# A change to a kernel

A Trainium2 kernel in raw Bass. Each change is traced through the code before it is run; then its result is given, and at the end why.

## The inputs

From the reference program:

~~~python
D_MODEL = 2048
BATCH = 1
SEQ = 256
DEPTH = 1
RET_HEADS = 8
RET_QK_DIM = 128
RET_V_DIM = 256
RET_QK_WIDTH = RET_HEADS * RET_QK_DIM
RET_V_WIDTH = RET_HEADS * RET_V_DIM
RET_CHUNK = 128
ROPE_BASE = 10000.0
S5_GROUP = 16
S5_WIDTH = D_MODEL // 2
S5_GROUPS = S5_WIDTH // S5_GROUP
S5_STATE = 64
DT_MIN = 1e-3
DT_MAX = 1e-1
D_FF = -(-8 * D_MODEL // (3 * 256)) * 256
NORM_EPS = 1e-6
GN_EPS = 1e-5
IN_SIZES = (RET_QK_WIDTH, RET_QK_WIDTH, RET_V_WIDTH, RET_V_WIDTH, S5_WIDTH, D_MODEL, D_MODEL)
IN_WIDTH = sum(IN_SIZES)
IN_SPLITS = tuple(int(s) for s in np.cumsum(IN_SIZES)[:-1])
BRANCH_WIDTH = D_MODEL // 2
N_BRANCH = 3
ATTN_HEAD_DIM = 128
ATTN_HEADS = BRANCH_WIDTH // ATTN_HEAD_DIM
ATTN_WIDTH = ATTN_HEADS * ATTN_HEAD_DIM
MOBA_BLOCK = 256
MOBA_TOPK = 3
QUERY_CHUNK = 64
GLA_HEADS = 4
GLA_VAL_DIM = BRANCH_WIDTH // GLA_HEADS
GLA_KEY_DIM = GLA_VAL_DIM // 2
GLA_KEY_WIDTH = GLA_HEADS * GLA_KEY_DIM
GLA_VAL_WIDTH = GLA_HEADS * GLA_VAL_DIM
CONV_K = 3
def setup_inputs(seed=0):
    out = dict(first_inputs(seed))
    for name, value in second_inputs(seed + 1).items():
        if name != "x":
            out[name + "_2"] = value
    return out
def setup_inputs(seed=0):
    import zlib
    import numpy as np
    out = dict(_drawn_inputs(seed))
    spreads = {}
    factors = {'ssm_a_re': 64.0,
     'norm1_w_2': 3.236,
     'gla_b_2': 8.0,
     'gla_norm_w_2': 40.344,
     'norm2_w_2': 16.528,
     'final_norm_w_2': 8.537}
    for name, (base, spread) in spreads.items():
        noise = np.random.default_rng([zlib.crc32(name.encode()), seed]).standard_normal(out[name].shape)
        drawn = base * np.exp(spread * noise) if base else spread * noise
        out[name] = __import__('jax').numpy.asarray(drawn.astype(out[name].dtype))
    for name, factor in factors.items():
        out[name] = (out[name] * factor).astype(out[name].dtype)
    return out
~~~

## The kernel

This version passes the check below. Parts that the changes do not touch are left out, as marked.

~~~python
from contextlib import ExitStack
import concourse.bass as bass
from concourse import mybir
F32 = mybir.dt.float32
F32R = mybir.dt.float32r
I32 = mybir.dt.int32
ALU = mybir.AluOpType
ACT = mybir.ActivationFunctionType
AX_X = mybir.AxisListType.X
P = 128
T = 256
D = 2048
KT = D // P
# ... lines 14 to 33 left out
SLOTS = 4
# ... lines 35 to 111 left out
class Own:
    def __init__(self, eng, sem):
        self.eng, self.sem, self.base, self.per, self.g, self.k, self.shift = eng, sem, 0, 0, 0, 0, 0
# ... lines 115 to 121 left out
    def mark(self, ins):
        ins.then_inc(self.sem, 1)
        self.k += 1
        return self.g * self.per + (self.base + self.k - self.shift)
    def step(self, ins):
        self.eng.wait_ge(self.sem, self.mark(ins))
# ... lines 128 to 131 left out
def program(nc, dram, out):
    stored, ph = schedule(), stages()
    with ExitStack() as ctx:
        def sb(stack, name, shape, dt=F32):
            return stack.enter_context(nc.sbuf_tensor(name, shape, dt))
        def sem(name):
            return ctx.enter_context(nc.semaphore(name))
# ... lines 139 to 169 left out
        with ExitStack() as block1:
            c_act = sb(block1, "c_act", [P, D])
            with ExitStack() as mixer:
                log_g = sb(mixer, "log_g_sb", [P, HEADS])
                wv = [[], []]
                with ExitStack() as shared:
                    wv[0] = [sb(shared, f"wv_a{n}", [P, 4, 4, P]) for n in range(4)]
# ... lines 177 to 186 left out
                with ExitStack() as shared:
                    wv[1] += [sb(shared, f"wv_b{n}", [P, 4, 4, P]) for n in range(2)]
# ... lines 189 to 196 left out
                with ExitStack() as shared:
                    wv[1].append(sb(shared, "wv_b2", [P, 4, 4, P]))
# ... lines 199 to 212 left out
                with ExitStack() as shared:
                    wv[1].append(sb(shared, "wv_b3", [P, 4, 4, P]))
# ... lines 215 to 234 left out
                    s5_round = sb(before, "s5_round", [P, 2, S5_TILES, RAMP])
                with ExitStack() as after:
                    y1 = sb(after, "y1", [P, KT, T])
            with ExitStack() as ffn:
                f1 = sb(ffn, "ffn1_split", [P, FF, 2 * T], F32R)
                f1_a = [sb(ffn, f"ffn1_a{i}", [P, T]) for i in range(2)]
                f1_b = [sb(ffn, f"ffn1_b{i}", [P, T]) for i in range(2)]
                f1_t = [sb(ffn, f"ffn1_t{i}", [P, T]) for i in range(2)]
        with ExitStack() as block2:
            with ExitStack() as mixer:
                o_att = sb(mixer, "o_att_split", [P, HEADS, 2 * T], F32R)
                o_gla = sb(mixer, "o_gla_split", [P, GLA_HEADS, 2, 2 * T], F32R)
                with ExitStack() as early:
                    ago = sb(early, "ago_sb", [P, 2, T])
                    slopes = sb(early, "slopes_sb", [P, HEADS])
                    causal = sb(early, "causal_sb", [P, 2, P], I32)
                    carry = sb(early, "carry_sb", [P, T])
                    gla_up = sb(early, "gla_up_sb", [RANK, 512])
                    gla_b = sb(early, "gla_b_sb", [P, GLA_HEADS])
                    gla_norm = sb(early, "gla_norm_sb", [P, 2])
                    gla_ad = sb(early, "gla_ad", [RANK, T])
                    ex = sb(early, "ex", [P, 2, T])
                    pre = sb(early, "pre", [P, 2, T])
                    ex_t = sb(early, "ex_t", [P, 384])
                    av_n = sb(early, "av_n", [P, 2, P])
                    sm = sb(early, "sm", [P, 4, 2])
                    with ExitStack() as first:
                        with ExitStack() as shared:
                            wa_raw = sb(shared, "wa_raw", [P, KT, RANK])
                        wa_lo = sb(first, "wa_lo", [P, KT, RANK], F32R)
                        wa_hi = sb(first, "wa_hi", [P, KT, RANK], F32R)
                    a_last = sb(early, "a_last", [P, GLA_HEADS, GLA_CHUNKS])
                y_conv = sb(mixer, "y_conv_split", [P, HALF, 2 * T], F32R)
                with ExitStack() as early:
                    log_a = sb(early, "log_a", [P, GLA_HEADS, T])
                    a_in = sb(early, "a_in", [P, GLA_HEADS, T])
                    a_out = sb(early, "a_out", [P, GLA_HEADS, T])
                    a_end = sb(early, "a_end", [P, GLA_HEADS, T])
                t0 = sb(mixer, "merge0", [P, KT, T])
                conv_w = sb(mixer, "conv_w_sb", [P, HALF, 3])
                with ExitStack() as early:
                    gq = sb(early, "gq", [P, T])
                    gk = sb(early, "gk", [P, T])
                    gv_t = sb(early, "gv_t", [P, 2, T])
                    gr_t = sb(early, "gr_t", [P, 2, T])
                    gr_act = sb(early, "gr_act", [P, 2, T])
                    q_in = [sb(early, f"q_in{i}", [P, T]) for i in range(2)]
                    k_in = sb(early, "k_in", [P, T])
                    k_dec = sb(early, "k_dec", [P, T])
                    gv_n = sb(early, "gv_n", [P, 2, T])
                    k_dec_n = sb(early, "k_dec_n", [P, 3, P])
                    intra = sb(early, "intra", [P, 2, P])
                    state = [sb(early, f"state{i}", [P, T]) for i in range(3)]
                    go = sb(early, "go", [P, 2, T])
                    go_sq = sb(early, "go_sq", [P, 2, T])
                    go_std = sb(early, "go_std", [P, T])
                    go_rstd = sb(early, "go_rstd", [P, T])
                    att_q = [sb(early, f"att_q{i}", [P, T]) for i in range(2)]
                    att_k = [sb(early, f"att_k{i}", [P, T]) for i in range(2)]
                    att_v = [sb(early, f"att_v{i}", [P, T]) for i in range(2)]
                with ExitStack() as late:
                    mixed = sb(late, "mixed_split", [P, KT, 2 * T], F32R)
                    with ExitStack() as conv:
                        cb = sb(conv, "conv_b", [P, T])
                        cc = sb(conv, "conv_c", [P, T])
                        cu = sb(conv, "conv_u", [P, T])
                        cp = sb(conv, "conv_p", [P, T + 2])
                        cy = sb(conv, "conv_y", [P, T])
                    mg = [sb(late, f"mg{i}", [P, T]) for i in range(2)]
                    br = [sb(late, f"br{i}", [P, T]) for i in range(3)]
                    y_out = sb(late, "y_out", [P, T])
            with ExitStack() as ffn:
                f2 = sb(ffn, "ffn2_split", [P, FF, 2 * T], F32R)
                f2_a = [sb(ffn, f"ffn2_a{i}", [P, T]) for i in range(2)]
                f2_b = [sb(ffn, f"ffn2_b{i}", [P, T]) for i in range(2)]
                f2_t = [sb(ffn, f"ffn2_t{i}", [P, T]) for i in range(2)]
                y_down = sb(ffn, "y_down", [P, T])
        def bank(name):
            return ctx.enter_context(nc.psum_tensor(name, [P, 2 * T], F32))
        acc = [bank("acc0"), bank("acc1")]
# ... lines 315 to 321 stand in the diff
        slot_free = [sem(f"slot_free{s}") for s in range(SLOTS)]
        hi_done, lo_done = sem("hi_done"), sem("lo_done")
        evac_done, sum_done = sem("evac_done"), sem("sum_done")
        c_in, x_in, bias_in, start_in, late_in = (sem(n) for n in ("c_in", "x_in", "bias_in", "start_in", "late_in"))
        ones_set, part_done = sem("ones_set"), sem("part_done")
        c_tanh = sem("c_tanh")
        sq_done, std_done = sem("sq_done"), sem("std_done")
        sq_used = sem("sq_used")
        n_done, n_hi, h_done = sem("n_done"), sem("n_hi"), sem("h_done")
        dve_own, act_own, pool_own = sem("dve_own"), sem("act_own"), sem("pool_own")
        s5_trig, s5_params = sem("s5_trig"), sem("s5_params")
        s5_b_in = [sem(f"s5_b_in{i}") for i in range(2)]
        s5_c_in = [sem(f"s5_c_in{i}") for i in range(2)]
        z_done, z_used = sem("z_done"), sem("z_used")
        s5_turned, s5_angle, s5_waves, s5_cos, s5_sine = (
            sem(n) for n in ("s5_turned", "s5_angle", "s5_waves", "s5_cos", "s5_sine"))
        s5_c_done, s5_scanned, scan_done, y_part = (
            sem(n) for n in ("s5_c_done", "s5_scanned", "scan_done", "y_part"))
        s5_y_done, s5_sq, s5_in, s5_tanh, s5_m, s5_hi, s5_done = (
            sem(n) for n in ("s5_y_done", "s5_sq", "s5_in", "s5_tanh", "s5_m", "s5_hi", "s5_done"))
        R = {n: sem("ret_" + n) for n in ("qk", "rope", "g", "decay", "scored", "masked", "gated", "summed", "var",
                                          "std", "scale", "normed", "back", "tanh", "out", "hi", "done")}
        A = {n: sem("att_" + n) for n in ("turned", "scored", "v_n", "max", "exp", "p", "p_turned", "p_t", "summed",
                                          "hi", "done")}
        B = {n: sem("gla_" + n) for n in ("qk", "turned", "scored", "v_n", "intra", "kv", "s1", "states", "summed", "o",
                                          "var", "std", "tanh", "out", "hi", "done")}
        B0 = {n: sem("gate_" + n) for n in ("hi", "lo", "down", "half", "ad", "z", "zb", "abs", "ln", "log", "cum", "decays", "norm", "zero")}
        mm_done, mm_hi, mm_split = sem("mm_done"), sem("mm_hi"), sem("mm_split")
        m_done = sem("m_done")
        f_scaled = sem("f_scaled")
        f_tanh, f_done, f_hi, f_split = sem("f_tanh"), sem("f_done"), sem("f_hi"), sem("f_split")
        cv_done, cv_hi, cv_split = sem("cv_done"), sem("cv_hi"), sem("cv_split")
        t0_done, mt_done, mx_done, mx_hi, mx_split = (sem(n) for n in ("t0_done", "mt_done", "mx_done", "mx_hi", "mx_split"))
        y_done = sem("y_done")
        out_ready, out_sent = sem("out_ready"), sem("out_sent")
        aside_in, aside_free = [[sem(f"aside_{n}{k}") for k in range(2)] for n in ("in", "free")]
        early_rows = [aside_y, aside_r]
        aside = {"glu": [aside_u, aside_s], "out1": [aside_u, aside_s], "down1": aside_d}
        aside_after = {"glu": (s5_done, HALF), "down1": (sum_done, ph["ffb"].out_count(ph["ffb"].iters - 1, 7))}
        block = ctx.enter_context(nc.Block())
        def opening(g):
            return isinstance(g, int) and g == 0
        def some(n):
            return not isinstance(n, int) or n > 0
        def gate_of(g, i):
            return first_gates[:, i, 0:T] if opening(g) else gate[:]
        def bodies(eng, p, first=0, last=0):
            for g in range(first):
                yield g
            if p.iters - last == first + 1:
                yield first
            elif p.iters - last > first:
                with eng.Fori(first, p.iters - last) as g:
                    yield g
            for g in range(p.iters - last, p.iters):
                yield g
        S5_Z = [0, 2, 4, 6]
        S5_Y = [4, 6, 8, 10]
        WAVES_AT = [6, 1]
        S5_FIRST = {"heads": 0, "ret": 4}
        S5_TAIL = [m - len(ph["ret"].tiles) for m in S5_Y if m >= len(ph["ret"].tiles)]
        def s5_due(name, g, m, lead=0):
            n = len(ph[name].tiles)
            due = []
            for i, at in enumerate(S5_Y):
                back = (at - lead) // n
                if (at - lead) % n == m and not (back and name == "heads" and opening(g)):
                    due.append((i, 4 * (S5_FIRST[name] - back) + i))
            return due
        GLU_OPENING = [(0, b) for b in (0, 1, 3, 4, 6, 7, 9, 2, 10, 5)] + [
            (1, 0), (0, 8), (1, 1), (0, 11), (1, 3), (1, 4), (1, 2), (1, 6), (1, 7), (1, 5), (1, 9), (1, 10), (1, 8), (1, 11)]
        HEAD_BLOCKS = [n for n, (kind, _) in enumerate(stored["heads"].blocks) if kind == W]
        HEAD_ROWS = [n for n, (kind, _) in enumerate(stored["heads"].blocks) if kind == ADA]
        U_ROWS = [n for n, (kind, _) in enumerate(stored["u"].blocks) if kind == ADA]
        V_BLOCK = (HEAD_BLOCKS[2], HEAD_BLOCKS[8])
        HEAD_BLOCKS = [HEAD_BLOCKS[n] for n in (0, 1, 4, 5, 6, 7, 10, 11)]
        EARLY_ROWS = [row for g in range(2) for row in (("u", g, U_ROWS[0]), ("u", g, U_ROWS[1]),
                                                        ("heads", 2 * g, HEAD_ROWS[4]), ("heads", 2 * g + 1, HEAD_ROWS[4]))]
        EARLY_ROWS += [("heads", 0, HEAD_ROWS[n]) for n in range(4)]
        ret_flat = ret[:].rearrange("p h j c -> p (h j) c")
        gla_flat = o_gla[:].rearrange("p h j c -> p (h j) c")
        @block.sync
        def _(sp):
            sp.dma_start(c_act[:], dram["c_rows"]).then_inc(c_in, 16)
            for n in range(2):
                at = slice(8 * n, 8 * n + 8)
                sp.dma_start(x[:, at, :], dram["x_t"][:, at, :]).then_inc(x_first[n], 16)
            def row_words(name, g, block):
                at = stored[name].offsets[block]
                return dram["w_" + name][g, at:at + KT * P * P].rearrange("(p c) -> p c", p=P)
            def modulation_rows(k):
                for j, row in enumerate((k, KT + k)):
                    slot = 2 * (k % 2) + j
                    if k >= 2:
# ... lines 416 to 437 stand in the diff
                sp.dma_start(raw[m % SLOTS][:].rearrange("p k c -> p (k c)"), src).then_inc(raw_in[m % SLOTS], 16)
            def early_row(n):
                name, g, block = EARLY_ROWS[n]
                if n >= 2:
                    sp.wait_ge(aside_free[n % 2], n // 2)
                else:
                    sp.wait_ge(v_done, len(v_banks))
                sp.dma_start(early_rows[n % 2][:], row_words(name, g, block)).then_inc(aside_in[n % 2], 16)
            rows = iter(range(len(EARLY_ROWS)))
            for g in range(ph["u"].iters):
                for m in range(4):
                    weight(ph["u"], g, m, row_words("u", g, m))
                    if g > 0:
                        early_row(next(rows))
                if g == 0:
                    early_row(next(rows))
                    early_row(next(rows))
            for g in bodies(sp, ph["heads"], first=1):
                for m in range(8):
                    weight(ph["heads"], g, m, row_words("heads", g, HEAD_BLOCKS[m]))
                    if opening(g) and m not in (5, 7):
                        early_row(next(rows))
                    elif not opening(g) and m == 2:
                        sp.wait_ge(aside_free[0], g + (len(EARLY_ROWS) // 2 - 1))
                        sp.dma_start(early_rows[0][:], row_words("heads", g, HEAD_ROWS[0])).then_inc(aside_in[0], 16)
            for g in bodies(sp, ph["ret"], first=2):
                for m in range(8):
                    weight(ph["ret"], g, m, row_words("ret", g, m))
                    if not opening(g) and m in (1, 4, 7):
                        n = (1, 4, 7).index(m)
                        if n == 0:
                            sp.wait_ge(s5_done, HALF // 2)
                        if not isinstance(g, int) or n:
                            sp.wait_ge(late_row_free, 3 * g + (n - 3))
                        sp.dma_start(aside_z[:], row_words("heads", g, HEAD_ROWS[1 + n])).then_inc(late_row_in, 16)
            for name, p in ph.items():
                if name in ("ada", "u", "heads", "ret"):
                    continue
                if name == "out1":
                    sp.wait_ge(s5_done, HALF)
                    sp.dma_start(x[:], dram["x_t"]).then_inc(x_in, 16)
                for g in bodies(sp, p, first=2 if name == "glu" else name == "att"):
                    if name == "glu" and isinstance(g, int) and g == 1:
                        continue
                    for g, at in GLU_OPENING if name == "glu" and opening(g) else [(g, at) for at in range(len(p.blocks))]:
                        (kind, n), offset = p.blocks[at], p.offsets[at]
                        m, i = p.weights_until(at), p.asides_until(at)
                        src = dram["w_" + name][g, offset:offset + n * P * P].rearrange("(p c) -> p c", p=P)
                        if name == "att" and opening(g) and m == SLOTS:
                            sp.wait_ge(std_done, 4)
                            for dst, late in ((wa_raw, "gla_down"), (ago, "ago"), (slopes, "slopes"), (causal, "chunk_causal"),
                                              (carry, "chunk_carry"), (gla_up, "gla_up"), (gla_b, "gla_b"),
                                              (gla_norm, "gla_norm"), (conv_w, "conv_w")):
                                sp.dma_start(dst[:], dram[late]).then_inc(late_in, 16)
                        if kind == W:
                            sp.wait_ge(slot_free[m % SLOTS], p.uses(g, m) - 1)
                            sp.dma_start(raw[m % SLOTS][:, 0:n, :].rearrange("p k c -> p (k c)"),
                                         src).then_inc(raw_in[m % SLOTS], 16)
                        else:
                            count = p.aside_count(g, i)
                            if name in aside_after:
                                sp.wait_ge(*aside_after[name])
                            k = i % p.beside
                            if not isinstance(count, int) or count > 1:
                                sp.wait_ge(aside_free[k], count - 1)
                            sp.dma_start(aside[name][k][:], src).then_inc(aside_in[k], 16)
            for kt in range(0, KT, 2):
                sp.wait_ge(out_ready, kt + 2)
                sp.dma_start(out[kt:kt + 2].rearrange("k p t -> p k t"), x[:, kt:kt + 2, :]).then_inc(out_sent, 16)
            sp.wait_ge(out_sent, 16 * KT // 2)
        @block.tensor
        def _(pe):
            mm = nc.tensor.matmul
            def products(p, dst, s, t, moving, k, start, stop):
                if p.thirds:
                    mm(dst[:, 0:T], hi[s][:, t, :], moving[:, k, 0:T], start=start, stop=False)
                    mm(dst[:, 0:T], hi[s][:, t, :], moving[:, k, T:], start=False, stop=False)
                    return mm(dst[:, 0:T], lo[s][:, t, :], moving[:, k, 0:T], start=False, stop=stop)
                mm(dst[:], hi[s][:, t, :], moving[:, k, :], start=start, stop=False, skip_group_check=True)
                return mm(dst[:, T:], lo[s][:, t, :], moving[:, k, 0:T], start=False, stop=stop, skip_group_check=True)
            def product(p, g, o, pieces, last=None):
                count = p.out_count(g, o)
                dst = acc[o % 2]
                if not p.thirds and o < 2:
                    pe.wait_ge(evac_done, p.thirds_before - 1 + o)
                if not isinstance(count, int) or count > 2:
                    pe.wait_ge(evac_done if p.thirds else sum_done, count - 2)
                for i, (m, t0, n, moving, k0) in enumerate(pieces):
                    whole, s = p.tiles_of(m), m % SLOTS
                    if t0 == 0:
                        pe.wait_ge(lo_done, p.weight_count(g, m))
                    for t in range(n):
                        end = i == len(pieces) - 1 and t == n - 1
                        if last and i == len(pieces) - 1 and t == n - last[2]:
                            pe.wait_ge(*last[0:2])
                        ins = products(p, dst, s, t0 + t, moving, k0 + t, i == 0 and t == 0, end)
                    if t0 + n == whole:
                        ins.then_inc(slot_free[s], 1)
                    elif i == len(pieces) - 1:
                        ins.then_inc(part_done, 1)
            def opening_pair(p, ready):
                pe.wait_ge(lo_done, p.weight_count(0, 1))
                if p.thirds_before:
                    pe.wait_ge(evac_done, p.thirds_before)
                if p.first_out:
                    pe.wait_ge(evac_done if p.thirds else sum_done, p.first_out)
                for t in range(KT):
                    pe.wait_ge(h_done, ready + t + 1)
                    for o in range(2):
                        ins = products(p, acc[o], o, t, h, t, t == 0, t == KT - 1)
                        if t == KT - 1:
                            ins.then_inc(slot_free[o], 1)
            def add_squares(stage):
                if stage:
                    pe.wait_ge(std_done, stage)
                for kt in range(KT):
                    pe.wait_ge(sq_done, KT * stage + kt + 1)
                    mm(p_norm[:, 0:T], ones[:], tile[kt % 2][:], start=kt == 0, stop=kt == KT - 1).then_inc(sq_used, 1)
            def add_features(stage):
                pe.wait_ge(sq_used, KT * (stage + 1) - 1)
                mm(p_norm[:, 0:T], ones[:], sq_sum[:], start=True, stop=False)
                pe.wait_ge(sq_done, KT * (stage + 1))
                mm(p_norm[:, 0:T], ones[:], tile[1][:], start=False, stop=True).then_inc(sq_used, 1)
            def s5_steps(name, g, m, tail=False):
                base = 4 * S5_FIRST[name]
                for i, tile in s5_due(name, g, m):
                    ut = g + tile // 4
                    pe.wait_ge(s5_c_done, 4 * g + (tile + 1))
                    pe.wait_ge(scan_done, 4 * g + (tile + 1))
                    if i == 0 and not (isinstance(ut, int) and ut == 0):
                        pe.wait_ge(s5_y_done, ut)
                    for c in range(2):
                        ins = mm(p_y[:, 0:T], s5_c[i % 2][:, c, :], s5_x[i % 2][:, 1 - c, :], start=i == 0 and c == 0,
                                 stop=i == 3 and c == 1)
                    ins.then_inc(y_part, 1)
                if not tail and m in S5_Z:
                    i = S5_Z.index(m)
                    before = 4 * g + (base + i)
                    pe.wait_ge(s5_b_in[i % 2], 32 * g + 16 * (base // 2 + i // 2 + 1))
                    if not (isinstance(before, int) and before == 0):
                        pe.wait_ge(z_used, before)
                    for c in range(2):
                        ins = mm(p_z[:, c * T:(c + 1) * T], s5_b[i % 2][:, c, :], u[:, g + S5_FIRST[name], :],
                                 start=True, stop=True)
                    ins.then_inc(z_done, 1)
            pe.wait_ge(ones_set, 2)
            pe.wait_ge(start_in, 16 * 7)
            add_squares(0)
            def heads_values():
# ... lines 587 to 595 stand in the diff
                            if k == KT - 1:
                                ins.then_inc(v_done, 1)
                    if k < KT - 1:
                        ins.then_inc(v_step, 1)
            heads_values()
            p = ph["u"]
            pe.wait_ge(v_evac, 2)
            opening_pair(p, 0)
            for g in range(p.iters):
                for o in range(2 if g == 0 else 0, 4):
                    product(p, g, o, [(o, 0, 16, h, 0)])
            def ret_scores(n):
                pe.wait_ge(R["rope"], n)
                mm(p_score[:, 0:T], qk_rot[:, 1, 0:P], qk_rot[:, 0, :], start=True, stop=True)
                mm(p_score[:, T:T + P], qk_rot[:, 1, P:T], qk_rot[:, 0, P:T], start=True, stop=True).then_inc(R["scored"], 1)
            def ret_values(n, head):
                pe.wait_ge(R["masked"], n)
                mm(p_o[:, 0:T], scores[:, 0:P], v_heads[:, head, 0, :], start=True, stop=True)
                mm(p_o[:, T:], scores[:, P:T], v_heads[:, head, 0, :], start=True, stop=False)
                mm(p_o[:, T:], scores[:, T:T + P], v_heads[:, head, 1, :], start=False, stop=True).then_inc(R["summed"], 1)
            def ret_back(n):
                pe.wait_ge(R["normed"], n)
                for j in range(2):
                    for s in range(2):
                        ins = nc.tensor.transpose(p_norm[:, j * T + s * P:j * T + (s + 1) * P],
                                                  o_t[:, s, j * P:(j + 1) * P], ident[:])
                ins.then_inc(R["back"], 1)
            def head_product(p, g, m, n):
                i, r = divmod(m, 4)
                if r == 0:
                    pe.wait_ge(*((R["qk"], n) if some(n) else (evac_done, ph["u"].outs * ph["u"].iters - 1)))
                elif r == 2:
                    pe.wait_ge(*((R["g"], n) if some(n) else (evac_done, ph["u"].outs * ph["u"].iters)))
                pe.wait_ge(lo_done, p.weight_count(g, m))
                s, half = m % SLOTS, slice(r % 2 * T, (r % 2 + 1) * T)
                for t in range(KT):
                    ins = products(p, acc[r // 2][:, half], s, t, h, t, t == 0, t == KT - 1)
                ins.then_inc(slot_free[s], 1)
            p = ph["heads"]
            pe.wait_ge(v_evac, 8)
            pe.wait_ge(s5_trig, 1)
            for g in bodies(pe, p, first=1):
                for m in range(8):
                    i, r = divmod(m, 4)
                    n = 2 * g + i
                    head_product(p, g, m, n)
                    if r == 0 and some(n):
                        ret_values(n, n - 1)
                    elif r == 3:
                        ret_scores(n + 1)
                        if some(n):
                            ret_back(n)
                    s5_steps("heads", g, m)
            p = ph["ret"]
            pe.wait_ge(R["qk"], HEADS)
            pe.wait_ge(R["g"], HEADS)
            for g in bodies(pe, p, first=1):
                for m in range(8):
                    last = None
                    if opening(g) and m == 4:
                        pe.wait_ge(R["done"], HEADS - 1)
                        last = (R["done"], HEADS, 2)
                    product(p, g, m, [(m, 0, 16, ret_flat if m >= 4 else h, 0)], last)
                    if opening(g) and m == 0:
                        ret_values(HEADS, HEADS - 1)
                    elif opening(g) and m == 2:
                        ret_back(HEADS)
                    s5_steps("ret", g, m)
            p = ph["glu"]
            for g in bodies(pe, p, first=1):
                if opening(g):
                    for m in range(4):
                        product(p, g, m, [(m, 0, 16, h, 0)])
                        if m in S5_TAIL:
                            s5_steps("ret", ph["ret"].iters, m, tail=True)
                    pe.wait_ge(s5_done, HALF)
                    for i in range(4):
                        for c in range(2):
                            product(p, g, 4 + 2 * i + c, [(4 + i, 8 * c, 8, y_ssm, 0)])
                else:
# ... lines 676 to 737 left out
            for g in bodies(pe, p, first=1):
                for m in range(12):
                    i, r = divmod(m, 3)
# ... lines 741 to 763 left out
            def gla_states(g, i, n, par):
                pe.wait_ge(B["v_n"], n)
                for c, dst in enumerate((p_y[:, 0:T], p_y[:, T:], p_z[:, T:])):
                    ins = mm(dst, k_dec_n[:, c, :], gv_n[:, c // 2, :], start=True, stop=True)
# ... lines 768 to 785 left out
            for g in bodies(pe, p, first=1):
                for m in range(12):
                    i, r = divmod(m, 6)
# ... lines 789 to 826 left out
        def _(act):
# ... lines 828 to 834 left out
            def product_done(p, g, m, part=None):
                if part is None:
                    act.wait_ge(slot_free[m % SLOTS], p.uses(g, m))
                else:
                    act.wait_ge(part_done, part)
            def evac(p, g, o, m, dst, part=None, tanh=False):
                product_done(p, g, m, part)
                src = acc[o % 2][:, 0:T]
                (run(dst, src, ACT.Tanh, scale=0.5) if tanh else run(dst, src, COPY)).then_inc(evac_done, 1)
# ... lines 844 to 848 left out
            def square_of(stage, src, kt, par):
                n = kt + (16 * stage)
                if not isinstance(n, int) or n >= 2:
                    act.wait_ge(sq_used, n - 1)
                run(tile[par][:], src, ACT.Square).then_inc(sq_done, 1)
# ... lines 854 to 874 left out
            def values_out(bank):
                n, s = divmod(bank, 2)
# ... lines 877 to 886 left out
            def start():
                act.dma_start(b_ada[:], dram["b_ada_c"]).then_inc(bias_in, 16)
                for dst, name in ((s5_a, "s5_a"), (gains, "gains"), (ident, "identity"), (rope, "rope"),
                                  (lag, "lag"), (log_g, "log_g"), (s5_d, "s5_d")):
                    act.dma_start(dst[:], dram[name]).then_inc(start_in, 16)
# ... lines 892 to 896 left out
                for kt in range(KT):
                    if kt % 8 == 0:
                        act.wait_ge(x_first[kt // 8], 16)
                    square_of(0, x[:, kt, :], kt, kt % 2)
# ... lines 901 to 995 left out
            for g in bodies(act, p, first=1):
                own.enter(4, g, first=1)
                for m in range(8):
                    i, r = divmod(m, 4)
# ... lines 1000 to 1042 left out
            def glu_halves(p, g, o, m, i):
# ... lines 1044 to 1046 left out
                evac(p, g, o, m, val_a[:], part=d + 1)
# ... lines 1048 to 1096 left out
            def ffn(p, pair0, dst, first, a, b, t, stage=None):
                for g in bodies(act, p, first=p.opens or stage is not None):
                    for i in range(4):
# ... lines 1100 to 1110 left out
                        run(dst[:, 4 * g + (first + i), 0:T], a[i % 2][:], COPY, scale=0.5).then_inc(f_hi, 1)
# ... lines 1112 to 1129 left out
            def gate_half():
                act.wait_ge(B0["down"], 1)
                run(gla_ad[:], p_score[0:RANK, T:], COPY).then_inc(B0["half"], 1)
# ... lines 1133 to 1168 left out
            for g in bodies(act, p, first=1):
                for m in range(12):
                    i, r = divmod(m, 3)
# ... lines 1172 to 1207 left out
            for g in bodies(act, p, first=1):
                for m in range(12):
                    i, r = divmod(m, 6)
# ... lines 1211 to 1248 left out
        def _(dve):
# ... lines 1250 to 1262 left out
            def whole(p, g, o, m, dst, own_use=False, part=None):
                if part is None:
                    dve.wait_ge(slot_free[m % SLOTS], p.uses(g, m))
                else:
                    dve.wait_ge(part_done, part)
                v.tensor_reduce(dst, acc[o % 2][:].rearrange("p (c t) -> p t c", c=2), AX_X, ADD).then_inc(sum_done, 1)
# ... lines 1269 to 1324 left out
            def s5_angles():
                def half_op(dst, src, s1, op0, s2=None, op1=None):
                    own.step(v.tensor_scalar(dst, src, s1, s2, op0) if op1 is None else
                             v.tensor_scalar(dst, src, s1, s2, op0, op1))
# ... lines 1329 to 1374 left out
            def first_lo(k):
                dve.wait_ge(n_hi, k + 1)
                dve.wait_ge(*((v_step, k + 1) if k < KT - 1 else (v_done, len(v_banks))))
# ... lines 1378 to 1480 left out
            for g in bodies(dve, p, first=1):
                own.enter(1 + 4 + (not opening(g)) + 2 * (2 - opening(g)), g, first=1)
                for m in range(8):
                    i, r = divmod(m, 4)
# ... lines 1485 to 1594 left out
            def ffn(name, pair0, dst, first, a, b, t, stds=None):
                p = ph[name]
                peel = p.opens or stds is not None
                for g in bodies(dve, p, first=peel):
                    scales = stds is not None and opening(g)
                    own.enter(4 + scales, g, first=peel)
                    for i in range(4):
# ... lines 1602 to 1615 left out
                        stt(dst[:, f + first, T:], a[i % 2][:], 0.5, dst[:, f + first, 0:T], MUL, SUB).then_inc(f_split, 1)
# ... lines 1617 to 1640 left out
            def gate_sum():
                dve.wait_ge(B0["half"], 1)
# ... lines 1643 to 1674 left out
            for g in bodies(dve, p, first=1):
                peeled = opening(g)
                own.enter(3 * (3 if peeled else 4) + 2 * peeled, g, first=1)
                for m in range(12):
                    i, r = divmod(m, 3)
# ... lines 1680 to 1721 left out
            for g in bodies(dve, p, first=1):
                prev = [not opening(g), True]
                own.enter(3 * sum(prev) + 3 * opening(g), g, first=1)
                for m in range(12):
                    i, r = divmod(m, 6)
# ... lines 1727 to 1734 left out
                    dst = (gq[:], gk[:], gv_t[:, 0, :], gv_t[:, 1, :], gr_t[:, 0, :], gr_t[:, 1, :])[r]
                    whole(p, g, m, m, dst, own_use=r == 1)
# ... lines 1737 to 1776 left out
            for g in bodies(dve, p):
                own.enter(2 * 2, g)
                for i in range(2):
                    d = 2 * g + i
                    for r in range(5):
                        if r in (0, 1, 2, 4):
                            ahead(p, g, 4 * i + min(r, 3))
                        whole(p, g, 5 * i + r, 4 * i + (0, 1, 2, 2, 3)[r], (mg + br)[r][:], own_use=r == 4,
                              part=2 * g + (KT + i + 1) if r == 2 else None)
# ... lines 1786 to 1820 left out
            for kt in range(KT):
                stt(x[:, kt, :], x[:, kt, :], gains[:, 6, kt:kt + 1], rstd[:], MUL, MUL).then_inc(out_ready, 1)
        @block.gpsimd
        def _(pool):
# ... lines 1825 to 1834 left out
            def sum_squares(stage):
# ... lines 1836 to 1839 left out
                for kt in range(KT - 4, KT - 1):
                    add_square(KT * stage + kt + 1, kt % 2)
            def s5_factors():
                MUL, ADD, SUB = ALU.mult, ALU.add, ALU.subtract
                scaled = lambda dst, src, by: nc.gpsimd.tensor_scalar(dst, src, by, None, MUL)
# ... lines 1845 to 1884 left out
            def c_scaled(i, s, uses):
                pool.wait_ge(s5_c_in[i % 2], 16 * uses)
                part = s5_c[i % 2][:, :, 32 * i:32 * i + 32]
                by = s5_f[:, one(s), :, :].rearrange("p s a c -> p (s a) c")
                own.step(tt(s5_prod[:], part.unsqueeze(1).to_broadcast([P, 2, 2, 32]),
                            by.unsqueeze(3).to_broadcast([P, 2, 2, 32]), ALU.mult))
                tt(part, s5_prod[:, :, 0, :], s5_prod[:, :, 1, :], ALU.add).then_inc(s5_c_done, 1)
# ... lines 1892 to 1938 left out
        it = iter(blocks)
# ... lines 1940 to 2028 left out
def kernel(**inputs):
# ... lines 2030 to 2034 left out
    dram = {k: nc.dram_tensor(k, v.shape, mybir.dt.from_np(v.dtype), kind="ExternalInput").ap() for k, v in arrays.items()}
# ... lines 2036 to 2039 left out
~~~

## The check

Each version is built for the chip and then run in the instruction-level simulator with its race detector on. The run must end, and the outputs must be finite and agree with the reference within bounds. A version can fail by a data race, a semaphore race, a deadlock, NaN or inf, wrong values, a read of memory that it has not written, or a refusal by the build. The simulator fills memory that was never written with NaN and refuses most reads of bytes that still belong to an earlier tile.

## Change 1, to the kernel above

~~~diff
--- before.py
+++ after.py
@@ -315,7 +315,7 @@
         p_turn, p_score, p_o, p_norm, p_z, p_y = (bank(n) for n in ("p_turn", "p_score", "p_o", "p_norm", "p_z", "p_y"))
         v_banks = acc + [p_turn, p_score, p_o, p_norm, p_z, p_y]
         raw_in = [sem(f"raw_in{s}") for s in range(SLOTS)]
-        wv_in = [[sem(f"wv_in{b}{n}") for n in range(4)] for b in range(2)]
+        wv_in = [[sem(f"wv_in{b}{part}") for part in range(2)] for b in range(2)]
         x_first = [sem(f"x_first{n}") for n in range(2)]
         c_set, hf_done, v_step, v_done, v_evac = (sem(n) for n in ("c_set", "hf_done", "v_step", "v_done", "v_evac"))
         late_row_in, late_row_free = sem("late_row_in"), sem("late_row_free")
@@ -416,22 +416,23 @@
                         sp.wait_ge(slot_free[slot], k // 2)
                     sp.dma_start(raw[slot][:].rearrange("p k c -> p (k c)"),
                                  row_words("ada", row // 4, row % 4)).then_inc(raw_in[slot], 16)
-            def value_weights(quad):
-                if quad == 1:
+            def value_weights(two):
+                quad, part = divmod(two, 2)
+                if two == 2:
                     sp.wait_ge(c_set, 1)
                 if quad >= 2:
-                    sp.wait_ge(v_step, 4 * (quad - 1))
+                    sp.wait_ge(v_step, 4 * (quad - 2) + 2 * part + 2)
                 for n in range(4):
                     for half in range(2):
                         at = stored["heads"].offsets[V_BLOCK[n // 2]]
                         src = dram["w_heads"][2 * (n % 2) + half, at:at + 2 * KT * P * P].rearrange(
-                            "(j p c) -> p j c", j=2, p=P)[:, :, 4 * P * quad:4 * P * (quad + 1)]
-                        dst = wv[quad % 2][n][:, 2 * half:2 * half + 2, :, :].rearrange("p j k c -> p j (k c)")
-                        sp.dma_start(dst, src).then_inc(wv_in[quad % 2][n], 16)
+                            "(j p c) -> p j c", j=2, p=P)[:, :, 2 * P * two:2 * P * (two + 1)]
+                        dst = wv[quad % 2][n][:, 2 * half:2 * half + 2, 2 * part:2 * part + 2, :].rearrange("p j k c -> p j (k c)")
+                        sp.dma_start(dst, src).then_inc(wv_in[quad % 2][part], 16)
             modulation_rows(0)
-            for quad in range(4):
-                value_weights(quad)
-                for k in range(max(1, 4 * quad), 4 * quad + 4):
+            for two in range(KT // 2):
+                value_weights(two)
+                for k in range(max(1, 2 * two), 2 * two + 2):
                     modulation_rows(k)
             def weight(p, g, m, src):
                 sp.wait_ge(slot_free[m % SLOTS], p.uses(g, m) - 1)
@@ -587,9 +588,9 @@
                 for k in range(KT):
                     quad, kt = divmod(k, 4)
                     pe.wait_ge(hf_done, k + 1)
+                    if kt % 2 == 0:
+                        pe.wait_ge(wv_in[quad % 2][kt // 2], 128 * (quad // 2 + 1))
                     for n in range(4):
-                        if kt == 0:
-                            pe.wait_ge(wv_in[quad % 2][n], 32 * (quad // 2 + 1))
                         for s in range(2):
                             ins = mm(v_banks[2 * n + s][:], normed[:, k, T + s * P:T + (s + 1) * P], wv[quad % 2][n][:, :, kt, :],
                                      start=k == 0, stop=k == KT - 1)
~~~

### Trace

1. The diff, hunk by hunk.
 - Hunk 1: `wv_in` goes from 2 x 4 semaphores (buffer, n) to 2 x 2 (buffer, part).
 - Hunk 2a: `value_weights(quad)` becomes `value_weights(two)`. It alters the `c_set` and `v_step` waits, the source slice of `w_heads`, the destination slice of `wv[..][n]`, and the semaphore that is incremented.
 - Hunk 2b: the issuing loop becomes 8 trips, interleaving two modulation rows per trip.
 - Hunk 3: in `heads_values` the wait on `wv_in` moves out of the `n` loop, is made every second `kt`, and asks for 128 per round.

2. Semaphore names. `f"wv_in{b}{part}"` gives wv_in00, wv_in01, wv_in10 and wv_in11. Both printed users now index with `part` or `kt // 2`, each 0 or 1. Uses in the omitted lines cannot be seen. The kernel's count shrinks by four, so the number of hardware semaphores is no concern.

3. Source slice. `(j p c) -> p j c` with j=2, p=128 over 2·16·128·128 words gives c = 2048. The slice `2 * P * two:2 * P * (two + 1)` is 0:256 for two=0, 768:1024 for two=3, and 1792:2048 for two=7. The old slice was `4 * P * quad`. With two = 2·quad + part, the new start is 512·quad + 256·part, which is the old start plus part·256. All 2048 columns are covered once.

4. Destination. `wv[quad % 2][n]` is [128, 4, 4, 128]. `[:, 2 * half:2 * half + 2, 2 * part:2 * part + 2, :]` has shape [128, 2, 2, 128]. Merging `(k c)` is contiguous because k steps 128 elements, so the shape is [128, 2, 256], the same as the source. Dim 0 is the partitions, and later steps (512 and 1) stay within the row. Part 0 fills kt 0 and 1, part 1 fills kt 2 and 3. PE reads `wv[quad % 2][n][:, :, kt, :]`, so k=6 (quad 1, kt 2) reads what two=3 wrote from source columns 768 to 895, which are block 6. The mapping holds.

5. Does the count 128 fit? Each call runs 4 n by 2 halves, so 8 DMAs of 16 make 128 on one `wv_in[quad % 2][part]`. Calls on semaphore 00 are two=0 and two=4, on 01 two=1 and 5, on 10 two=2 and 6, on 11 two=3 and 7. PE waits 128·(quad // 2 + 1): 128 at quads 0 and 1, 256 at quads 2 and 3. Totals match. The old 32 came from 2 DMAs per n.

6. Can increments of the second round meet the wait of the first? The eight DMAs of one call share a semaphore and finish in any order, but only the full 128 satisfies the wait. The Trainium skill's DMA page warns that two in-flight DMAs sharing one semaphore can fill an intermediate count; here the threshold is the whole sum. The second round on 00 is two=4, issued after `sp.wait_ge(v_step, 2)`. `v_step` reaches 2 only after PE finished k=1, which follows PE's wait for 128 at k=0. So round two starts after the first wait was passed. For 01: two=5 waits v_step 4, after the wait at k=2. For 10: two=6 waits 6, after k=4. For 11: two=7 waits 8, after k=6. No wait can be met by mixed increments.

7. Are reads of the old data finished before overwriting? The formula is `4 * (quad - 2) + 2 * part + 2`. two=4 overwrites kt 0 and 1 of buffer 0, last read at k=0 and 1; v_step 2 means both k are done. two=5 overwrites kt 2 and 3, read at k=2 and 3; it waits 4. two=6 waits 6 for k=4 and 5; two=7 waits 8 for k=6 and 7. The increment `ins.then_inc(v_step, 1)` sits on the last matmul of each k below 15, and the TensorE page states that matmuls start and complete in program order. The release covers every n and s.

8. PE reads before data? The new wait stands at kt 0 and 2, ahead of the `n` loop. kt 1 and 3 lie in the same part as the preceding kt. Each wait covers all four n because all four feed the one semaphore. k=0, 2, 4, ..., 14 each wait; k=15 is covered by k=14's wait on semaphore 11 at 256.

9. The `c_set` wait. It was before the first write of `wv[1]` at quad 1; now it is at two=2, which is quad 1 part 0. two=3 comes later in SP program order, so it also follows the wait. Did modulation rows issued before it change? The old loop had rows 0 to 3 issued before quad 1. The new one: row 0 first, row 1 after two=0 (`max(1, 0)`, stop 2), rows 2 and 3 after two=1. Again 0 to 3. Whatever set `c_set` has the same inputs available.

10. Could the finer interleave deadlock SP? Row k waits `slot_free[slot]` at k // 2 from k=2, so it needs row k-2 consumed. Call two=t follows rows up to 2t-1, thus consumption of rows up to 2t-3. The consumers are partly omitted; `first_lo(k)` shows DVE waiting on `v_step` k+1, so consumption could be tied to PE's k. Of the weight calls, PE's k=2t-3 needs only call t-2, already issued; it also waits for `hf_done`, whose producer is in left-out lines. The explicit waits: two=4 needs k=1, with rows up to 7 issued; two=7 needs k=7, with rows up to 13 issued and calls up to 6. Neither closes a cycle. At each old quad boundary the same rows precede, and the `v_step` target there is 2 or 6 instead of 4 or 8, which is weaker.

11. Rows coverage: two=7 issues k=14 and 15, so all sixteen k are issued once, in order. `raw_in` and `slot_free` counts for the following `weight` calls are unchanged.

12. Later tiles over the `wv` space. PE's last reads stay at k=11 for buffer 0 and k=15 for buffer 1, with `v_done` unchanged, and every DMA write still completes before PE's read of it. Hidden lines that reuse the space through those signals meet the same order.

13. Forecast. No fault was found in the printed lines. The riskiest access is the half-buffer refill at two=4 while PE still reads kt 2 and 3 of the same tiles; the slice `2 * part:2 * part + 2` and the wait on `v_step` 2 close it, as the bytes are disjoint from those still in use. A residual risk lies in the omitted consumers of the modulation rows. The version is expected to pass.

Verdict before the run: it passes the check (chance of passing: 93 in 100).

### Result

The version passed the check. It also gave the right result on a Trainium2 chip.

## Why change 1 passed

A near version failed with a semaphore race:

~~~text
SemaphoreRace: PE (I-1450) waits for semaphore $104 wv_in00 >= 32, which can be met by SP (I-57) (incremented it to 16), SP (I-58) (incremented it to 32) and also by SP (I-67) (incremented it to 48), SP (I-68) (incremented it to 64): on hardware the wait may pass after either.
~~~

From that version to this one:

~~~diff
--- before.py
+++ after.py
@@ -316,5 +316,5 @@
         v_banks = acc + [p_turn, p_score, p_o, p_norm, p_z, p_y]
         raw_in = [sem(f"raw_in{s}") for s in range(SLOTS)]
-        wv_in = [[sem(f"wv_in{b}{n}") for n in range(4)] for b in range(2)]
+        wv_in = [[sem(f"wv_in{b}{part}") for part in range(2)] for b in range(2)]
         x_first = [sem(f"x_first{n}") for n in range(2)]
         c_set, hf_done, v_step, v_done, v_evac = (sem(n) for n in ("c_set", "hf_done", "v_step", "v_done", "v_evac"))
@@ -429,5 +429,5 @@
                             "(j p c) -> p j c", j=2, p=P)[:, :, 2 * P * two:2 * P * (two + 1)]
                         dst = wv[quad % 2][n][:, 2 * half:2 * half + 2, 2 * part:2 * part + 2, :].rearrange("p j k c -> p j (k c)")
-                        sp.dma_start(dst, src).then_inc(wv_in[quad % 2][n], 16)
+                        sp.dma_start(dst, src).then_inc(wv_in[quad % 2][part], 16)
             modulation_rows(0)
             for two in range(KT // 2):
@@ -589,7 +589,7 @@
                     quad, kt = divmod(k, 4)
                     pe.wait_ge(hf_done, k + 1)
+                    if kt % 2 == 0:
+                        pe.wait_ge(wv_in[quad % 2][kt // 2], 128 * (quad // 2 + 1))
                     for n in range(4):
-                        if kt % 2 == 0:
-                            pe.wait_ge(wv_in[quad % 2][n], 64 * (quad // 2) + 16 * (kt + 2))
                         for s in range(2):
                             ins = mm(v_banks[2 * n + s][:], normed[:, k, T + s * P:T + (s + 1) * P], wv[quad % 2][n][:, :, kt, :],
~~~

The weak point is that `value_weights` may issue `two=1` before PE consumes `two=0`, since nothing orders SP behind PE, or behind the completion of the DMAs of `two=0`, there. For k=0, PE must recognise exactly the DMAs of `two=0`.

`wv_in[quad % 2][part]` gives the two parts separate semaphores. Each round adds 4·2·16 = 128, and `128 * (quad // 2 + 1)` asks for the full sum. The next round on that semaphore waits for `v_step` 2, 4, 6 or 8. These values come only after PE has passed the first-round wait and finished reading that part.

The near version indexed `wv_in[quad % 2][n]`, so both parts of one `n` shared a semaphore. For kt=0 it waited `64 * (quad // 2) + 16 * (kt + 2)`, which is 32 in quads 0 and 1. The message shows I-57 and I-58 raising `wv_in00` to 16 and 32, and I-67 and I-68 raising it to 48 and 64. The second pair (by the loop order, n=0 of `two=1`) can fill the 32 before the first has landed.

The rule is in the message, and the Trainium skill's DMA page agrees: when DMAs in flight share a semaphore, a later one's early engine completions can satisfy a wait meant for an earlier one.

The trace in hindsight. The forecast was right. Step 6 decided it, on step 5's list of the calls on each semaphore: it asked whether second-round increments can meet the first wait and closed it with `v_step`. Step 5's 128 and 256 and step 7's 2, 4, 6 and 8 recount correctly.



Step 6 discussed only rounds on one semaphore; that adjacent parts use different semaphores, the near version's point, appears in steps 1, 2 and 5 without being weighed as the protection. Step 10 rested on left-out consumers of the modulation rows, step 12 on left-out reuse of the space, and step 2 on unseen uses of `wv_in`. The pass settles these doubts for the simulator, and the reported chip run gave the right result.

To carry over. When a DMA stream is split into smaller pieces, check whether two pieces can be in flight on one semaphore while a wait asks for only the first; give each such piece its own semaphore, or order the later issue behind that wait or behind the completion of the pieces it counts.
